# A change to a kernel

A Trainium2 kernel in raw Bass. Each change is traced through the code before it is run; then its result is given, and at the end why.

## The inputs

From the reference program:

~~~python
D_MODEL = 1024
BATCH = 1
SEQ = 512
DEPTH = 2
GRID_W = 64
CTX_LEN = 256
HEAD_DIM = 64
NA_HEADS = 6
NA_DIM = NA_HEADS * HEAD_DIM
NA_ROWS = 8
NA_COLS = 16
NA_QBLOCK = 16
NA_KSPAN = 32
HG_HEADS = 6
HG_DK = 64
HG_DV = 64
HG_DIM = HG_HEADS * HG_DV
HG_CHUNK = 64
CONV_DIM = 256
CONV_WIDTH = 3
MIX_DIM = NA_DIM + HG_DIM + CONV_DIM
N_EXPERTS = 16
EXPERT_DIM = 512
EC_CAPACITY_FACTOR = 2
ROPE_BASE = 10000.0
NORM_EPS = 1e-6
N_MOD = 6
N_A_LAYERS = DEPTH // 2
N_B_LAYERS = DEPTH - N_A_LAYERS
A_HEADS = D_MODEL // (2 * HEAD_DIM)
A_VDIM = 2 * HEAD_DIM
A_QK_WIDTH = A_HEADS * 2 * HEAD_DIM
A_V_WIDTH = A_HEADS * A_VDIM
B_HEADS = D_MODEL // HEAD_DIM
B_WIDTH = B_HEADS * HEAD_DIM
FFN_HIDDEN = 256 * ((8 * D_MODEL // 3 + 255) // 256)
BLOCK_Q = 128
NUM_BUCKETS = 32
MAX_DISTANCE = 128
N_MOD_2 = 9
EPS = 1e-6
_drawn_inputs = setup_inputs
def setup_inputs(seed=0):
    out = dict(first_inputs(seed))
    for name, value in second_inputs(seed + 1).items():
        if name != "x":
            out[name + "_2"] = value
    return out
def setup_inputs(seed=0):
    import zlib
    import numpy as np
    out = dict(_drawn_inputs(seed))
    spreads = {}
    factors = {'na_q_norm': 8.0,
     'na_k_norm': 8.0,
     'na_rpb': 6.395,
     'hg_norm': 3.269,
     'norm_g_2': 7.381,
     'a_lambda_2': 37.638,
     'a_subln_g_2': 25.517,
     'kv_ada_b_2': 7.976,
     'kv_norm_g_2': 8.0,
     'final_g_2': 8.079}
    for name, (base, spread) in spreads.items():
        noise = np.random.default_rng([zlib.crc32(name.encode()), seed]).standard_normal(out[name].shape)
        drawn = base * np.exp(spread * noise) if base else spread * noise
        out[name] = jnp.asarray(drawn.astype(out[name].dtype))
    for name, factor in factors.items():
        out[name] = (out[name] * factor).astype(out[name].dtype)
    return out
~~~

## The kernel

This version passes the check below. Parts that the changes do not touch are left out, as marked.

~~~python
from contextlib import ExitStack
import numpy as np
import concourse.bass as bass
from concourse import mybir
F32 = mybir.dt.float32
I32 = mybir.dt.int32
U32 = mybir.dt.uint32
F32R = mybir.dt.float32r
ALU = mybir.AluOpType
ACT = mybir.ActivationFunctionType
AX = mybir.AxisListType.X
P = 128
D = 1024
KT = D // P
NLAT, NCTX = 512, 256
NTOK = NLAT + NCTX
DEPTH = 2
NA_HEADS, DH = 6, 64
HEADS_PER_TILE = P // DH
NA_TILES = NA_HEADS // HEADS_PER_TILE
GRID_W, NA_ROWS, NA_COLS = 64, 8, 16
# ... lines 22 to 26 left out
CAP_LAT, CAP_CTX = 2 * NLAT // N_EXP, 2 * NCTX // N_EXP
N_MOD1, N_MOD2 = 6, 9
FFN = 2816
FT = FFN // P
# ... lines 31 to 36 left out
TILE = KT * P
# ... lines 38 to 40 left out
PT = {}
# ... lines 42 to 44 left out
T_Q, T_K, T_HQ, T_F, T_G = PT[Q0], PT[K0], PT[HQ0], PT[FF0], PT[G0]
N_PT = len(PT)
# ... lines 47 to 58 left out
PCOL, N_PARAM = param_columns()
# ... lines 60 to 66 left out
CCOL, N_CONST = const_columns()
# ... lines 68 to 96 left out
    inside = (kc >= first) & (kc < first + NA_COLS) & (r >= 0)
# ... lines 98 to 124 left out
FIRST = {}
_g = 0
for _name, _count in PLAN:
    FIRST[_name] = _g
# ... lines 129 to 135 left out
        self.sem = ctx.enter_context(nc.semaphore(name))
        self.count = 0
    def reserve(self, n):
        base = self.count
        self.count += n
        return base
def build(nc, wtile, wmod, wshift, conds, params, consts, rope, onehot, biases, x_in, out, dbg=None, dbg_name="X", upto=99, limit=10 ** 9):
    with ExitStack() as ctx:
# ... lines 144 to 149 left out
        X = sb_split("X", KT * NTOK)
        H = sb_split("H", 8192)
        ring = sb_split("ring", SLOTS * TILE)
        PB = sb_split("PB", 23552)
# ... lines 154 to 165 left out
        X_R, H_R, ring_R, PB_R, small_R = (nc.alloc_sbuf_tensor_at(f"{name}_r", [P, n], F32R, offset=byte) for name, (byte, n) in at_byte.items())
        psum = ctx.enter_context(nc.psum_tensor("psum", [P, 8 * 512], F32))
        bank = [psum[:, 512 * i:512 * i + 512] for i in range(8)]
        rel_once = nc.dram_tensor("rel_once", (A_HEADS, 1, REL_W), F32, kind="Internal").ap()
        rel_rows = nc.dram_tensor("rel_rows", (A_HEADS, P, REL_W), F32, kind="Internal").ap()
        x_save = nc.dram_tensor("x_save", (P, KT * NTOK), F32, kind="Internal").ap()
# ... lines 172 to 201 left out
        x_saved, x_loaded = sig("x_saved"), sig("x_loaded")
        rope_loaded, rope_moved, conv_moved = sig("rope_loaded"), sig("rope_moved"), sig("conv_moved")
        bias_loaded = [sig(f"bias_loaded{p}") for p in range(NA_TILES)]
        head_scaled = sig("head_scaled")
# ... lines 206 to 213 left out
        tile_normed, tile_high = sig("tile_normed"), sig("tile_high")
# ... lines 215 to 230 left out
        head_squared, head_summed, head_read, head_root = sig("head_squared"), sig("head_summed"), sig("head_read"), sig("head_root")
# ... lines 232 to 234 left out
        Hv = H[:, 0:KT * NTOK].rearrange("p (k t) -> p k t", k=KT)
        pt = lambda i, a=0, b=NTOK: PB[:, i * NTOK + a:i * NTOK + b]
        pr = lambda name, i=0, n=1: par[:, PCOL[name] + i:PCOL[name] + i + n]
        cn = lambda name, a, b: con[:, CCOL[name] + a:CCOL[name] + b]
        ident = cn("ident", 0, P)
        ones = cn("ones", 0, P)
        blk = cn("blk", 0, P)
        VN = PB[:, N_PT * NTOK:N_PT * NTOK + TT * NA_DIM].rearrange("p (t n) -> p t n", t=TT)
        VI = PB[:, N_PT * NTOK + TT * NA_DIM:N_PT * NTOK + 2 * TT * NA_DIM].rearrange("p (t n) -> p t n", t=TT)
        mcol = lambda which, i: mods[cur[0]][:, 72 * which + i:72 * which + i + 1]
# ... lines 245 to 256 left out
        def stage(flowing=False, **programs):
            start = {e: s.count for e, s in done.items()}
            for name, program in programs.items():
                def body(eng, name=name, program=program):
                    for other, s in done.items():
                        if not flowing and other != name and start[other] > seen[name].get(other, 0):
                            eng.wait_ge(s.sem, start[other])
                            seen[name][other] = start[other]
                    program(eng)
                    eng.drain().then_inc(done[name].sem, 1)
                {"tensor": block.tensor, "scalar": block.scalar, "vector": block.vector,
                 "gpsimd": block.gpsimd}[name](body)
                done[name].reserve(1)
# ... lines 270 to 273 left out
        V = lambda eng, ins: chain(eng, dve_step, ins)
# ... lines 275 to 351 left out
        def begin(squares):
# ... lines 353 to 363 left out
            def sca(eng):
# ... lines 365 to 379 left out
            def vec(eng):
# ... lines 381 to 412 left out
        class LoadedSquares:
# ... lines 414 to 418 left out
            def sca(self, eng, before_last):
# ... lines 420 to 427 left out
            def ten(self, eng):
# ... lines 429 to 471 left out
        WIDE = ((part(H, 0, NTOK), part(X, 0, NTOK)), (part(H_R, 0, NTOK), part(X_R, 0, NTOK)))
        SLIM = ((part(H, 0, NLAT), part(H, KT * NLAT, NLAT)), (part(H_R, 0, NLAT), part(H_R, KT * NLAT, NLAT)))
        OVER = ((part(PB, 0, NLAT), part(PB, KT * NLAT, NLAT)), (part(PB_R, 0, NLAT), part(PB_R, KT * NLAT, NLAT)))
        MIXED = ((part(PB, 0, NTOK), part(PB, KT * NTOK, NTOK)), (part(PB_R, 0, NTOK), part(PB_R, KT * NTOK, NTOK)))
# ... lines 476 to 481 left out
        class Squares:
            def __init__(self, updated, with_ctx, buffers, banks=(6, 7), last=(1, 1), by_part=False, freed=None, moved=None, taken=0):
# ... lines 484 to 487 left out
                order = [(k, w) for w in range(len(self.parts)) for k in range(KT)] if by_part else [(k, w) for k in range(KT) for w in range(len(self.parts))]
# ... lines 489 to 495 left out
            def sca(self, eng, before_last):
# ... lines 497 to 506 left out
            def one(self, eng, k, w):
                a, b, _ = self.parts[w]
# ... lines 509 to 512 left out
                src = Xv[:, k, a:b]
                if len(self.square(k, w).shape) == 3:
                    src = src.rearrange("p (x t) -> p x t", x=2)
                nc.scalar.activation(self.square(k, w), src, ACT.Square).then_inc(square_ready.sem, 1)
# ... lines 517 to 529 left out
            def ten(self, eng):
# ... lines 531 to 540 left out
        def norm_modulate(weight, shift, scale, with_ctx, squares, split=None, temp=None, saved=None, weights=None, flowing=True, loads=None, emitted=None):
            parts = token_parts(with_ctx)
# ... lines 543 to 545 left out
            highs, normed = (tile_high.reserve(KT), tile_normed.reserve(KT)) if split else (0, 0)
            at = temp if split else (lambda k, a, b: Hv[:, k, a:b])
            def ten(eng):
                if squares is not None:
                    squares.ten(eng)
            def vec(eng):
# ... lines 552 to 568 left out
                for k in range(KT if split else 0):
                    eng.wait_ge(tile_high.sem, highs + k + 1)
# ... lines 571 to 573 left out
                    ins.then_inc(tile_normed.sem, 1)
# ... lines 575 to 578 left out
            def sca(eng):
                if squares is not None:
                    squares.sca(eng, split_first)
                    eng.wait_ge(squares_summed.sem, squares.b_sum + 1)
                    inverse_root(eng, [(rb[:, a:b], bank[squares.banks[w]][:, 0:b - a]) for a, b, w in parts], rb[:, 0:end], D).then_inc(root_ready.sem, 1)
                else:
                    split_first(eng)
                for k in range(KT if shift is not None else 0):
# ... lines 587 to 590 left out
                    if split:
                        ins.then_inc(tile_high.sem, 1)
# ... lines 593 to 599 left out
            stage(flowing=flowing, tensor=ten, vector=vec, scalar=sca, gpsimd=poo)
            return highs, normed
        def lines(T, at, n, width):
            return [T[:, at + i * width:at + (i + 1) * width] for i in range(n)]
# ... lines 604 to 623 stand in the diff
            hi0, lo0 = high_ready.reserve(n), low_ready.reserve(n)
            def split_high(eng, j):
                filled(eng, g0 + j)
                if j >= ahead:
                    eng.wait_ge(tile_used, g0 + j - ahead + 1)
                elif settled is not None:
                    eng.wait_ge(tile_used, settled)
                nc.scalar.copy(high(j), slot(g0 + j)).then_inc(high_ready.sem, 1)
            def split_low(eng, j):
                eng.wait_ge(high_ready.sem, hi0 + j + 1)
                nc.vector.tensor_tensor(low(g0 + j), slot(g0 + j), high(j).bitcast(F32), ALU.subtract).then_inc(low_ready.sem, 1)
            def passes(eng, j):
                eng.wait_ge(high_ready.sem, hi0 + j + 1)
                yield high(j), (0, 1)
                eng.wait_ge(low_ready.sem, lo0 + j + 1)
                yield low(g0 + j), (0,)
            def halves(eng, j):
                eng.wait_ge(high_ready.sem, hi0 + j + 1)
                eng.wait_ge(low_ready.sem, lo0 + j + 1)
                return high(j), low(g0 + j)
            return split_high, split_low, passes, halves
        def project(name, first, n, src, dest, with_ctx, scale=1.0, weights=None, normed=None, beside=None, form=None, loads=None, needs=None, inside=None, more=0, early=None):
            g0 = FIRST[name] + first
# ... lines 647 to 651 left out
            split_high, split_low, passes, _ = weights or weight_parts(g0, n)
            if inside is not None:
                inside.follow(lambda j: fa + j + 1, lambda j: fv + n_ctx[j] + 1)
            def ten(eng):
# ... lines 656 to 675 left out
            def sca(eng):
                for j in range(0 if weights else 2):
                    split_high(eng, j)
                for j in range(n):
# ... lines 680 to 683 left out
                    eng.wait_ge(tile_used, g0 + j + 1)
# ... lines 685 to 693 left out
            def vec(eng):
                for j in range(0 if weights else 2):
                    split_low(eng, j)
                for j in range(n):
                    if j + 2 < n + more:
                        split_low(eng, j + 2)
                    if on_dve[j]:
                        eng.wait_ge(tile_used, g0 + j + 1)
                        nc.vector.tensor_scalar(dest(j, 1), bank[2 * (j % 2) + 1][:, 0:NCTX], form(j)[1], None, ALU.mult).then_inc(dve_freed.sem, 1)
# ... lines 703 to 710 left out
            def fetch(eng):
                if early is not None:
                    early(eng)
                else:
                    eng.wait_ge(tile_normed.sem, normed[1] + 1)
# ... lines 716 to 718 left out
        def project_rows(name, first, groups, width, src, dest, n_tok, weights, freed, beside=None, inside=None):
            g0 = FIRST[name] + first
            n = 4 * groups
            fa = act_freed.reserve(n_tok * groups)
            split_high, split_low, passes, _ = weights
            ob = lambda c, t: (n_tok * c + t) % 8
            before = lambda c, t: n_tok * c + t - 8
            def ten(eng):
# ... lines 727 to 752 left out
            def sca(eng):
                for j in range(n):
# ... lines 755 to 760 left out
                    if j % 4 == 3:
                        eng.wait_ge(tile_used, g0 + j + 1)
                        if inside is not None and j == n - 1:
                            inside.move(eng)
                        for t in range(n_tok):
                            nc.scalar.copy(dest(j // 4, t), bank[ob(j // 4, t)][:, 0:width]).then_inc(act_freed.sem, 1)
# ... lines 767 to 769 left out
            def vec(eng):
                for j in range(n):
                    if j >= 2:
                        split_low(eng, first + j)
                    if beside is not None and j == 1:
                        beside.magnitude(eng)
                    if beside is not None and j == 4:
                        beside.running(eng)
                    if inside is not None and j in (4, 5, 6):
# ... lines 779 to 791 stand in the diff
            turned = lambda k: bank[4 + k % 4]
            def ten(eng):
                for k in range(KT if rows else 0):
                    if k >= 4:
                        eng.wait_ge(tile_normed.sem, normed[1] + k - 3)
# ... lines 797 to 803 stand in the diff
                        last = len(x_parts) == 1
                        for k in range(KT):
                            for x in x_parts:
                                for a, e, w in parts:
                                    mm = nc.tensor.matmul(bank[2 * (j % 2) + w][:, 0:e - a], w_part[:, k * P:(k + 1) * P], parts_at[1][x](k, a, e),
# ... lines 809 to 817 stand in the diff
                    else:
                        ins = nc.scalar.copy(parts_at[1][0](k, 0, end), src[:, k, 0:end])
                    ins.then_inc(tile_high.sem, 1)
                for j in range(2, KT):
# ... lines 822 to 830 stand in the diff
                        ins = nc.vector.scalar_tensor_tensor(parts_at[1][1](k, 0, end), turned(k), rows[1], high, ALU.mult, ALU.subtract)
                    else:
                        ins = nc.vector.tensor_tensor(parts_at[1][1](k, 0, end), src[:, k, 0:end], high, ALU.subtract)
                    ins.then_inc(tile_normed.sem, 1)
                if loaded_x is not None:
                    eng.wait_ge(x_loaded.sem, loaded_x)
                for j in range(KT):
                    if j + 2 < KT:
                        split_low(eng, j + 2)
                    eng.wait_ge(tile_used, g0 + j + 1)
                    for a, e, w in parts:
# ... lines 842 to 848 stand in the diff
                self.end = NTOK if need_ctx else NLAT
                self.items = [(T_Q + i, pr("qn", l), token_parts(need_ctx)) for i in range(3)] + [(T_K + i, pr("kn", l), token_parts(True)) for i in range(3)]
                self.n = len(self.items)
                self.b_sq, self.b_sum, self.b_read, self.b_root, self.b_sc = (z.reserve(self.n) for z in (head_squared, head_summed, head_read, head_root, head_scaled))
                self.rope, self.moved, self.conv = rope_loaded.reserve(16) + 16, rope_moved.reserve(128) + 128, conv_moved.reserve(16) + 16
# ... lines 854 to 859 left out
            def ten(self, eng, j):
# ... lines 861 to 863 left out
                eng.wait_ge(head_squared.sem, self.b_sq + i + 1)
                if i:
                    eng.wait_ge(head_read.sem, self.b_read + i)
                for a, b, w in self.items[i][2]:
                    mm = nc.tensor.matmul(bank[4 + w][:, 0:b - a], blk, self.work(i)[:, a:b], start=True, stop=True)
                mm.then_inc(head_summed.sem, 1)
            def sca(self, eng, j):
# ... lines 871 to 874 left out
                eng.wait_ge(head_summed.sem, self.b_sum + i + 1)
                for a, b, w in self.items[i][2]:
                    ins = nc.scalar.activation(work[:, a:b], bank[4 + w][:, 0:b - a], ACT.Ln, bias=cn("eps", 0, 1), scale=1.0 / DH)
                ins.then_inc(head_read.sem, 1)
                eng.wait_ge(head_read.sem, self.b_read + i + 1)
                nc.scalar.activation(work[:, 0:end], work[:, 0:end], ACT.Exp, scale=-0.5).then_inc(head_root.sem, 1)
            def squares(self, eng, j):
# ... lines 882 to 884 left out
                tile, _, parts = self.items[i]
# ... lines 886 to 889 left out
                if i >= 2:
                    eng.wait_ge(head_scaled.sem, self.b_sc + i - 1)
                if self.l == 0 and i == 1:
                    eng.wait_ge(rel_saved.sem, 16)
                nc.scalar.activation(self.work(i)[:, 0:end], pt(tile, 0, end), ACT.Square).then_inc(head_squared.sem, 1)
            def vec(self, eng, j):
# ... lines 896 to 900 left out
                tile, weight, parts = self.items[i]
                end = parts[-1][1]
                eng.wait_ge(head_root.sem, self.b_root + i + 1)
                nc.vector.scalar_tensor_tensor(pt(tile, 0, end), pt(tile, 0, end), weight, self.work(i)[:, 0:end], ALU.mult, ALU.mult).then_inc(head_scaled.sem, 1)
            def conv_step(self, eng, i, step):
# ... lines 906 to 908 left out
                parts = token_parts(end == NTOK)
# ... lines 910 to 926 left out
            def banks_free(self, eng):
                eng.wait_ge(head_read.sem, self.b_read + self.n)
            def more_free(self, eng):
                eng.wait_ge(mod_used.sem, self.mods_done)
            def fetch(self, eng):
                eng.wait_ge(head_scaled.sem, self.b_sc + self.n)
# ... lines 933 to 963 left out
        def attention(units, S, ET, stats, sc_sets, odd_on_act=False, outputs=None):
# ... lines 965 to 980 left out
            scale = lambda u: small[:, u % 2 * P:(u % 2 + 1) * P]
# ... lines 982 to 985 left out
            def ten(eng):
# ... lines 987 to 1036 left out
            def sca(eng):
# ... lines 1038 to 1062 left out
                for u in range(n):
                    context_scores(u + 1)
                    for r, tiles in enumerate(rounds(u)):
                        if r % 2 == 0 or odd_on_act:
# ... lines 1067 to 1070 left out
                            nc.scalar.copy(ET[u % 2][:, tiles[0] * P:(tiles[-1] + 1) * P], bank[tb[r % 2]][:, 0:len(tiles) * P]).then_inc(copied_.sem, 1)
# ... lines 1072 to 1080 left out
            def vec(eng):
# ... lines 1082 to 1130 left out
        def neighbourhood(l):
            units = []
            for pair in range(NA_TILES):
                for j in range(NLAT // P):
                    halves = [slice(64 * o, 64 * o + 64) for o in range(2)]
# ... lines 1136 to 1142 left out
                    units.append(dict(
# ... lines 1144 to 1147 left out
                        pv=lambda m, t, pair=pair: VN[:, t, (2 * pair + m) * DH:(2 * pair + m + 1) * DH], out=None, dst=Hv[:, pair, j * P:(j + 1) * P]))
            return units
        def context_attention():
            units = []
            for pair in range(NA_TILES):
                for j in range(NCTX // P):
                    base = (T_Q + pair) * NTOK + NLAT + j * P
                    kbase = (T_K + pair) * NTOK + NLAT
                    units.append(dict(
                        nk=NCTX, width=DH,
                        qk=[(o, 0, NCTX, PB[64 * o:64 * o + 64, base:base + P], PB[64 * o:64 * o + 64, kbase:kbase + NCTX]) for o in range(2)],
                        pre=lambda eng, S, bs: nc.vector.tensor_scalar(S, two_banks(bs, NCTX), DH ** -0.5, None, ALU.mult), pre_a=None,
# ... lines 1160 to 1166 stand in the diff
            lbcol = lambda c: lbc[:, c:c + 1]
            lbneg = lambda c: lbc[:, 6 + c:7 + c]
            NC = TT
            cells = [(d, i) for d in range(2) for i in range(3)]
# ... lines 1171 to 1175 left out
            query = lambda k: piece(pt(T_HQ + cells[of(k)][1]), k)
# ... lines 1177 to 1192 left out
            halves = (64, 32, 16)
            by = lambda ap, n: ap.rearrange("p (c t) -> p c t", t=n)
            side = lambda ap, m, z: by(ap, 2 * halves[m])[:, :, z * halves[m]:(z + 1) * halves[m]]
            order = [[4, 5, 0, 1, 2, 3], [5, 4, 3, 2, 1, 0]]
# ... lines 1197 to 1207 left out
            b_ex, b_de, b_ce = expo_ready.reserve(4 * NPIECE), decay_ready.reserve(5 * NPIECE), cell_ready.reserve(NPIECE)
            b_sr, b_bc, b_pr, b_or, b_oc = (z.reserve(nw) for z in (scores_ready, between_copied, probs_ready, out_ready, out_copied))
            b_kt, b_kc, b_su, b_st = (z.reserve(nl) for z in (probsT_ready, probsT_copied, sums_ready, state_ready))
            b_cl = between_cleared.reserve(2)
# ... lines 1212 to 1217 stand in the diff
            between = lambda u, o: bank[2 * (upto_w[u] % 2) + o][:, 0:P]
            within = lambda u, o: bank[2 * (upto_w[u] % 2) + o][:, P:2 * P]
            pair_of = lambda x, a: psum[:, 1024 * (x % 2):1024 * (x % 2) + 1024].rearrange("p (o t) -> p o t", o=2)[:, :, a:a + P]
# ... lines 1221 to 1223 left out
            def ten(eng):
                def scores(u):
# ... lines 1226 to 1230 left out
                    if wanted[u]:
# ... lines 1232 to 1237 left out
                        for m, half in enumerate(halves):
                            lv = levels(c)[m]
                            keys = padded(c) if m == 2 else lv
                            for base in range(0, P, 2 * half):
                                kb, qb = base + half * d, base + half * (1 - d)
                                row, rows = (kb, half) if m < 2 else (base, 2 * half)
# ... lines 1244 to 1269 left out
                def output(u):
# ... lines 1271 to 1279 left out
                    for o in range(2):
                        mm = nc.tensor.matmul(outb(u)[64 * o:64 * o + 64, 0:P], VI[:, ch, (2 * i + o) * DH:(2 * i + o + 1) * DH],
                                              acc(u)[:, o * P:(o + 1) * P], start=True, stop=(v == 0))
                    for o in range(2 if v else 0):
# ... lines 1284 to 1310 stand in the diff
                    A(eng, nc.scalar.activation(key, raw, ACT.Abs))
                    nc.scalar.activation(key, key, ACT.Exp, scale=-1.0).then_inc(act_step.sem, 1)
                    act_step.reserve(1)
                    return act_step.count
                def logarithm(k, at):
                    key = piece(kk(of(k)), k)
                    eng.wait_ge(act_step.sem, at)
                    nc.scalar.activation(key, key, ACT.Ln, bias=one).then_inc(gate_log.sem, 1)
                def complement(k):
# ... lines 1320 to 1323 left out
                    nc.scalar.activation(key, key, ACT.Exp, scale=-1.0).then_inc(gate_sig.sem, 1)
                def bounded(k):
                    low = piece(lf(of(k)), k)
                    eng.wait_ge(gate_bound.sem, b_gb + k + 1)
                    nc.scalar.activation(low, low, ACT.Ln).then_inc(gate_full.sem, 1)
                def level_decay(k, m):
# ... lines 1330 to 1335 left out
                    nc.scalar.activation(side(wide, m, d), side(lv, m, d), ACT.Exp, scale=-1.0).then_inc(decay_ready.sem, 1)
                def near_decay(k):
# ... lines 1338 to 1340 left out
                    nc.scalar.activation(q, q, ACT.Exp).then_inc(decay_ready.sem, 1)
                def far_decay(k):
# ... lines 1343 to 1351 left out
                    nc.scalar.activation(scan, scan, ACT.Exp, scale=-1.0 if d else 1.0).then_inc(decay_ready.sem, 1)
                def keys(u):
                    if leads[u]:
# ... lines 1355 to 1358 left out
                        nc.scalar.copy(keysT(u), bank[4][:, 0:P]).then_inc(probsT_copied.sem, 1)
                def copy_between(u):
                    if wanted[u]:
# ... lines 1362 to 1365 left out
                        nc.scalar.copy(acc(u).rearrange("p (o t) -> p o t", o=2), pair_of(x, 0)).then_inc(between_copied.sem, 1)
                def take(u):
                    c, v, ch, d, i = units[u]
                    if wanted[u] and d == 0:
                        eng.wait_ge(out_ready.sem, b_or + upto_w[u] + 1)
# ... lines 1371 to 1385 stand in the diff
                logarithm(1, magnitude(1))
                complement(0)
                if l:
# ... lines 1389 to 1396 left out
                begun = magnitude(2)
                keys(0)
                copy_between(0)
                for u in range(n):
# ... lines 1401 to 1417 left out
                    if (c, v) == (0, 2):
                        begun = magnitude(3)
# ... lines 1420 to 1435 left out
                    if (c, v) == (4, 5):
                        reload(eng)
                    if (c, v) in HEAD_SQUARE:
# ... lines 1439 to 1447 stand in the diff
                    eng.wait_ge(gate_log.sem, b_gl + k + 1)
                    V(eng, nc.vector.scalar_tensor_tensor(low, raw, 0.0, key, ALU.min, ALU.subtract))
                    nc.vector.tensor_tensor(key, raw, low, ALU.subtract).then_inc(gate_key.sem, 1)
# ... lines 1451 to 1467 left out
                def level_shift(k, m):
# ... lines 1469 to 1472 left out
                    nc.vector.tensor_tensor(by(piece(levels(c)[m], k), 2 * half), v, ref, ALU.subtract).then_inc(expo_ready.sem, 1)
# ... lines 1474 to 1517 left out
                def advance(u):
# ... lines 1519 to 1524 left out
                    if v == 0:
                        ins = nc.vector.tensor_copy(state[1], bank[6][:, 0:DH])
                    else:
                        eng.wait_ge(state_ready.sem, b_st + upto_l[u])
                        ins = nc.vector.scalar_tensor_tensor(state[(v + 1) % 2], state[v % 2], decay(d, i, ch), bank[6][:, 0:DH], ALU.mult, ALU.add)
                    ins.then_inc(state_ready.sem, 1)
# ... lines 1531 to 1538 stand in the diff
                pad(1)
                V(eng, nc.vector.memset(carry, 1.0))
                V(eng, nc.vector.memset(by(carry, P)[:, :, 0:1], 0.0))
                low_log(0)
# ... lines 1543 to 1556 left out
                for u in range(n):
# ... lines 1558 to 1594 left out
                        if far and l:
                            bounds(k + 1)
                        far_product(k)
                    if v == 5 and far:
# ... lines 1599 to 1607 stand in the diff
            ROWS = CAP_LAT + CAP_CTX
            M = ROWS if with_ctx else CAP_LAT
            PAIRS, QUADS = N_EXP * CAP_LAT // P, N_EXP * CAP_CTX // P
            CTX0 = 32
            OUTL = PB[:, 0:PAIRS * D].rearrange("p (e n) -> p e n", e=PAIRS)
            OUTC = PB[:, PAIRS * D:(PAIRS + QUADS) * D].rearrange("p (e n) -> p e n", e=QUADS)
            OUTL_R = PB_R[:, 0:PAIRS * D].rearrange("p (e n) -> p e n", e=PAIRS)
            OUTC_R = PB_R[:, PAIRS * D:(PAIRS + QUADS) * D].rearrange("p (e n) -> p e n", e=QUADS)
            high_at = (PAIRS + QUADS) * D
            rows_at = high_at + 2 * TILE
# ... lines 1618 to 1633 left out
            g0 = FIRST[f"exp_{l}"]
            n_tiles = 12 * N_EXP
            AHEAD = 4
# ... lines 1637 to 1639 left out
            split_high, split_low, passes, _ = weight_parts(g0, n_tiles, lambda j: high[j % AHEAD], AHEAD)
# ... lines 1641 to 1663 left out
            def ten(eng):
# ... lines 1665 to 1766 left out
            def sca(eng):
# ... lines 1768 to 1778 left out
                def put(e):
# ... lines 1780 to 1782 left out
                    for s in range(2):
                        ins = nc.scalar.activation(OUTL[r, e // 2, 512 * s:512 * s + 512], bank[6 + s][0:CAP_LAT, :], ACT.Copy, scale=gate_of[0:CAP_LAT, e:e + 1])
                        if with_ctx:
                            ins = nc.scalar.activation(OUTC[rc, e // 4, 512 * s:512 * s + 512], bank[6 + s][CAP_LAT:ROWS, :], ACT.Copy,
                                                       scale=gate_of[CAP_LAT:ROWS, e:e + 1])
# ... lines 1788 to 1816 left out
            def vec(eng):
# ... lines 1818 to 1903 left out
        def swiglu(l, s, gate, weights, normed, squares, beside=None, freed=None):
# ... lines 1905 to 1969 left out
                def out(j):
                    eng.wait_ge(tile_used, tile_out(j))
                    nc.vector.scalar_tensor_tensor(Xv[:, j, 0:NLAT], bank[4 + j % 2][:, :], coef[:, 16 + j:17 + j], Xv[:, j, 0:NLAT],
                                                   ALU.mult, ALU.add).then_inc(dve_freed.sem, 1)
# ... lines 1974 to 2001 left out
        def differential(weights, normed, taken):
# ... lines 2003 to 2006 left out
            for h in range(A_HEADS):
                for j in range(4):
                    nk = (j + 1) * P
                    far = max(0, nk - 2 * P)
                    def pre(eng, S, bs, h=h, nk=nk, far=far):
# ... lines 2012 to 2015 left out
                        bias = BT2[:, h, 2 * P - (nk - far):2 * P].unsqueeze(1).broadcast_to([P, 2, nk - far])
                        return nc.vector.scalar_tensor_tensor(S[:, :, far:nk], two_banks(bs, nk)[:, :, far:nk], DH ** -0.5, bias, ALU.mult, ALU.add)
                    def out(eng, o, r, h=h, j=j):
                        dst = OTOK[:, j, h * P:(h + 1) * P]
                        V(eng, nc.vector.tensor_scalar(dst, o[:, 1, :], r[:, 1:2], LAMBDA, ALU.mult, ALU.mult))
                        return nc.vector.scalar_tensor_tensor(dst, o[:, 0, :], r[:, 0:1], dst, ALU.mult, ALU.add)
# ... lines 2022 to 2085 left out
        def shared_kv(squares):
            weights = weight_parts(FIRST["kvw"], 16, settled=FIRST["kvw"] - 1)
            normed = norm_modulate(pr("kv_g", 0, 8), 72, 80, False, squares, SLIM, SLIM_TEMP, None, weights)
            freed = project("kvw", 0, 8, SLIM, lambda j, w: KV[:, j * NLAT:(j + 1) * NLAT], no_ctx(8), weights=weights, normed=normed, inside=Forget, more=2)
            project_rows("kvw", 8, 2, 512, SLIM, lambda c, t: KV[:, 4096 + t * D + 512 * c:4096 + t * D + 512 * c + 512], 4, weights, freed, Forget)
        class Forget:
# ... lines 2092 to 2095 left out
            def ten(eng, j):
# ... lines 2097 to 2099 left out
            def sca(eng, j):
                if j == 2:
                    nc.scalar.copy(Forget.high, pr("fgate_w", 0, 176)).then_inc(forget_high.sem, 1)
            def vec(eng, j):
# ... lines 2104 to 2119 left out
            def logarithm(eng):
                eng.wait_ge(forget_taken.sem, 1)
                A(eng, nc.scalar.activation(Forget.t1, Forget.t1, ACT.Exp))
                nc.scalar.activation(Forget.t1, Forget.t1, ACT.Ln, bias=con[0:B_HEADS, CCOL["ones"]:CCOL["ones"] + 1]).then_inc(forget_log.sem, 1)
# ... lines 2124 to 2174 left out
        for l in range(DEPTH):
            need_ctx = l < DEPTH - 1
            cur[0] = l
            if upto <= 1: break
            if l:
                saved = x_saved.reserve(32) + 32
                cond_in = cond_loaded.reserve(16) + 16
                def keep(eng, k, w):
                    if w == 1 and k in (3, 7):
                        cols = slice((k - 3) * NTOK, (k + 1) * NTOK)
                        eng.dma_start(x_save[:, cols], X[:, cols]).then_inc(x_saved.sem, 16)
                    if w == 1 and k == 7:
                        eng.dma_start(PB[:, N_PT * NTOK:N_PT * NTOK + 3 * D], cond_save.broadcast_to([P, 3 * D])).then_inc(cond_loaded.sem, 16)
# ... lines 2188 to 2192 left out
            normed = norm_modulate(pr("norm1", 8 * l, 8), 0, 8, True, squares, WIDE, WIDE_TEMP, saved if l else None, weights, loads=None if l else squares.loads)
# ... lines 2194 to 2199 left out
            besides = [
                (Modulation([("mod1_0", 16, 32, 0, 0, 2), ("mod1_1", 0, 16, 1, 0, 2)], MOD_WIN, COND, N_PT),
                 [(0, 2, 16, 32, pr("b_mod", 16, 32)), (1, 2, 0, 16, pr("b_mod", 48, 16))]) if l == 0 else None,
                (Modulation([("mod1_1", 16, 32, 1, 0, 2), ("mod2_0", 0, 16, 0, 0, 1)], MOD_WIN, COND, N_PT, cond_in),
                 [(1, 2, 16, 32, pr("b_mod", 64, 32)), (0, 1, 0, 16, pr("ada_b", 0, 16))]) if l == 1 else None]
            n_ctx_free = {PT[i] for i in list(range(CB0, CB0 + 6)) + list(range(Q0, K0)) + list(range(G0, CB0))}
            inside = InputTiles(l, need_ctx, mod_used.count)
            freed = project(f"win_{l}", 0, N_PT, WIDE, dest(IN_ORDER), [need_ctx or j not in n_ctx_free for j in range(N_PT)],
                            weights=weights, normed=normed, beside=besides[l], inside=inside, more=2, early=None if l else lambda eng: eng.wait_ge(root_ready.sem, squares.b_root + 1),
                            form=lambda j: (ACT.Silu, 1.0) if j >= T_G else (ACT.Copy, DH ** -0.5 if T_HQ <= j < T_F else 1.0))
            if upto <= 3: break
            project_rows(f"win_{l}", N_PT, 2, NA_DIM, WIDE, lambda c, t: (VN, VI)[c][:, t, :], TT, weights, freed, None, inside)
            if upto <= 5: break
# ... lines 2213 to 2222 stand in the diff
            if upto <= 9: break
        if upto >= 20:
            for l in range(DEPTH):
                cur[0] = l
                if l == 1:
                    shared_kv(squares)
                    weights = swiglu_weights(l, 0)
                    normed = norm_modulate(pr("norm_g", 24 * l, 8), 0, 8, False, None, SLIM, SLIM_TEMP, None, weights, flowing=False)
                else:
# ... lines 2232 to 2237 left out
                    normed = norm_modulate(pr("norm_g", 24 * l, 8), 0, 8, False, squares, SLIM, SLIM_TEMP, None, weights)
# ... lines 2239 to 2241 left out
                swiglu(l, 0, 16, weights, normed, squares, first, (kv_saved.sem, 32) if l else None)
# ... lines 2243 to 2245 left out
                normed = norm_modulate(pr("norm_g", 24 * l + 8, 8), 24, 32, False, squares, SLIM, SLIM_TEMP, None, weights,
# ... lines 2247 to 2251 left out
                normed = norm_modulate(pr("norm_g", 24 * l + 16, 8), 48, 56, False, squares, SLIM, SLIM_TEMP, None, weights)
# ... lines 2253 to 2258 left out
            def store_tiles(eng):
                for k in range(0, KT, 2):
                    eng.wait_ge(norm_ready.sem, b_final + k + 2)
                    eng.dma_start(out[:, k:k + 2, :], Hv[:, k:k + 2, 0:NLAT]).then_inc(side_dma.sem, 16)
# ... lines 2263 to 2289 left out
def expert_tiles(gate, up, down):
    ins = [np.concatenate([row_tiles(g), row_tiles(u)]) for g, u in zip(gate, up)]
    outs = [w.reshape(4, P, TILE) for w in down]
    order = [ins[0]]
# ... lines 2294 to 2296 left out
def lay_out(inputs):
    a = {k: np.asarray(v) for k, v in inputs.items()}
    fam = {}
    for l in range(DEPTH):
# ... lines 2301 to 2306 left out
        for s in range(2):
            order = np.arange(2 * FT).reshape(2, FT).T.ravel()
# ... lines 2309 to 2347 left out
~~~

## The check

Each version is built for the chip and then run in the instruction-level simulator with its race detector on. The run must end, and the outputs must be finite and agree with the reference within bounds. A version can fail by a data race, a semaphore race, a deadlock, NaN or inf, wrong values, a read of memory that it has not written, or a refusal by the build. The simulator fills memory that was never written with NaN and refuses most reads of bytes that still belong to an earlier tile. The race detector takes semaphore waits and drains, with what follows from them, as order. Queue order serves between TensorE's matmuls and transposes, except in the row-tile case below; on another engine it does not order a compute instruction's write after an earlier compute instruction's read, whatever the distance. It also counts as data races, when nothing orders them, two engines on one PSUM bank and 32-partition quadrant, reads included; two matmuls from different row tiles of one tiling mode into one bank and quadrant; and two Pool instructions in which different Q7 cores both read or both write the same 16 partitions, the cores being counted from each operand's start partition. A wait on an engine's compute instruction covers its earlier compute instructions. Most reads of SBUF or PSUM bytes last written under another tensor's name are refused, padding included.

## Change 1, to the kernel above

~~~diff
--- before.py
+++ after.py
@@ -604,20 +604,22 @@
         SLIM_SQUARES = [[X[:, 0:KT * NTOK].rearrange("p (k t) -> p k t", k=KT)[:, a:a + 2, NLAT:NTOK] for a in (4, 6)]]
         SLIM_TEMP = part(H, KT * NLAT, NLAT)
         WIDE_TEMP = part(PB, 8 * NTOK, NTOK)
-        def first_pair(eng, weights, out, src, parts, normed):
+        def first_pair(eng, weights, out, src, parts, normed, order=range(KT), after=None):
             halves = [weights[3](eng, j) for j in range(2)]
-            for k in range(KT):
-                eng.wait_ge(tile_high.sem, normed[0] + k + 1)
+            for x, k in enumerate(order):
+                eng.wait_ge(tile_high.sem, normed[0] + x + 1)
                 for j in range(2):
                     for z in range(2):
                         for a, e, w in parts(j):
-                            nc.tensor.matmul(out(j, w)[:, 0:e - a], halves[j][z][:, k * P:(k + 1) * P], src[1][0](k, a, e), start=(k == 0 and z == 0), stop=False)
+                            nc.tensor.matmul(out(j, w)[:, 0:e - a], halves[j][z][:, k * P:(k + 1) * P], src[1][0](k, a, e), start=(x == 0 and z == 0), stop=False)
+                if after is not None:
+                    after(eng, x)
             for j in range(2):
-                for k in range(KT):
+                for x, k in enumerate(order):
                     if j == 0:
-                        eng.wait_ge(tile_normed.sem, normed[1] + k + 1)
+                        eng.wait_ge(tile_normed.sem, normed[1] + x + 1)
                     for a, e, w in parts(j):
-                        mm = nc.tensor.matmul(out(j, w)[:, 0:e - a], halves[j][0][:, k * P:(k + 1) * P], src[1][1](k, a, e), start=False, stop=(k == KT - 1))
+                        mm = nc.tensor.matmul(out(j, w)[:, 0:e - a], halves[j][0][:, k * P:(k + 1) * P], src[1][1](k, a, e), start=False, stop=(x == KT - 1))
                 mm.then_inc(tile_used, 1)
         def weight_parts(g0, n, high=lambda j: small_R[:, (j % 2) * TILE:(j % 2 + 1) * TILE], ahead=2, settled=None):
             low = lambda g: ring_R[:, (g % SLOTS) * TILE:(g % SLOTS + 1) * TILE]
@@ -779,13 +781,12 @@
                         inside.rotate(eng, 2 * j - 8)
                         inside.rotate(eng, 2 * j - 7)
             stage(flowing=True, tensor=ten, scalar=sca, vector=vec, **(dict(gpsimd=inside.fetch) if inside is not None else {}))
-        def residual(name, src, gate, with_ctx, parts_at, squares, loaded_x=None, rows=None):
+        def residual(name, src, gate, with_ctx, parts_at, squares, loaded_x=None, rows=None, begun=None):
             g0 = FIRST[name]
             fv = dve_freed.reserve(KT)
             squares.updated = lambda eng, k, w: eng.wait_ge(dve_freed.sem, fv + k + 1)
             parts = token_parts(with_ctx)
-            normed = tile_high.reserve(KT), tile_normed.reserve(KT)
-            weights = weight_parts(g0, KT)
+            normed, weights, order, after = begun or ((tile_high.reserve(KT), tile_normed.reserve(KT)), weight_parts(g0, KT), range(KT), None)
             split_high, split_low, passes, _ = weights
             end = NTOK if with_ctx else NLAT
             bt = out_turned.reserve(KT) if rows else 0
@@ -797,7 +798,7 @@
                     for t in range(4):
                         mm = nc.tensor.transpose(turned(k)[:, t * P:(t + 1) * P], rows[0](k, t), ident)
                     mm.then_inc(out_turned.sem, 1)
-                first_pair(eng, weights, lambda j, w: bank[2 * j + w], parts_at, lambda j: parts, normed)
+                first_pair(eng, weights, lambda j, w: bank[2 * j + w], parts_at, lambda j: parts, normed, order, after)
                 for j in range(2, KT):
                     eng.wait_ge(dve_freed.sem, fv + j - 1)
                     for w_part, x_parts in passes(eng, j):
@@ -809,9 +810,9 @@
                                                           start=(not last and k == 0 and x == 0), stop=(last and k == KT - 1))
                     mm.then_inc(tile_used, 1)
             def sca(eng):
-                split_high(eng, 0)
-                split_high(eng, 1)
-                for k in range(KT):
+                for j in range(0 if begun else 2):
+                    split_high(eng, j)
+                for k in range(0 if begun else KT):
                     if rows:
                         eng.wait_ge(out_turned.sem, bt + k + 1)
                         ins = nc.scalar.activation(parts_at[1][0](k, 0, end), turned(k), ACT.Copy, scale=rows[1])
@@ -822,9 +823,9 @@
                     split_high(eng, j)
                     squares.early(eng, j - 2)
             def vec(eng):
-                split_low(eng, 0)
-                split_low(eng, 1)
-                for k in range(KT):
+                for j in range(0 if begun else 2):
+                    split_low(eng, j)
+                for k in range(0 if begun else KT):
                     eng.wait_ge(tile_high.sem, normed[0] + k + 1)
                     high = parts_at[1][0](k, 0, end).bitcast(F32)
                     if rows:
@@ -842,7 +843,7 @@
                         ins = nc.vector.scalar_tensor_tensor(Xv[:, j, a:e], bank[2 * (j % 2) + w][:, 0:e - a], gate(w, j),
                                                              Xv[:, j, a:e], ALU.mult, ALU.add)
                     ins.then_inc(dve_freed.sem, 1)
-            stage(tensor=ten, scalar=sca, vector=vec)
+            stage(flowing=begun is not None, tensor=ten, scalar=sca, vector=vec)
         class InputTiles:
             def __init__(self, l, need_ctx, mods_done):
                 self.l, self.mods_done = l, mods_done
@@ -1160,7 +1161,7 @@
                         pv=lambda m, t, pair=pair: VN[:, NLAT // P + t, (2 * pair + m) * DH:(2 * pair + m + 1) * DH],
                         out=None, dst=Hv[:, pair, NLAT + j * P:NLAT + (j + 1) * P]))
             return units
-        def recurrence(l, need_ctx, moved, reload):
+        def recurrence(l, need_ctx, moved, reload, weights):
             KK = PB[:, 0:6 * NTOK]
             ZZ = PB[:, T_F * NTOK:(T_F + 6) * NTOK]
             one = cn("ones", 0, 1)
@@ -1212,6 +1213,12 @@
             heads = token_parts(need_ctx)
             b_hs, b_hm, b_hr, b_ht = head_squared.reserve(3), head_summed.reserve(3 * len(heads)), head_read.reserve(3 * len(heads)), head_root.reserve(3)
             last_tok = heads[-1][1]
+            b_hd = head_scaled.reserve(3)
+            normed = tile_high.reserve(KT), tile_normed.reserve(KT)
+            order_k = [0, 1, 2, 6, 7, 3, 4, 5]
+            head_work = lambda i, a, b: pt((15, 16, N_PT)[i], a, b)
+            TILE_HIGH = {(5, 0): (0,), (5, 1): (1,), (5, 2): (2, 6), (5, 3): (7, 3)}
+            TILE_LOW = {(5, 1): (0,), (5, 2): (1, 2), (5, 3): (6, 7), (5, 4): (3,)}
             HEAD_SQUARE = {(4, 2): 0, (5, 1): 1}
             HEAD_SUM = {(4, 4): (0, 0), (4, 5): (0, 1), (5, 2): (1, 0), (5, 3): (1, 1)}
             HEAD_APPLY = {(5, 0): 0, (5, 5): 1}
@@ -1284,27 +1291,28 @@
                         r = slice(64 * o, 64 * o + 64)
                         mm = nc.tensor.matmul(outb(u)[r, 0:P], state[v % 2][r, :], qs(c)[r, tok(u)], start=False, stop=True)
                     mm.then_inc(out_ready.sem, 1)
-                def head_sum(i, w):
-                    x = len(heads) * i + w
-                    a, b, _ = heads[w]
-                    if w == 0:
-                        eng.wait_ge(head_squared.sem, b_hs + i + 1)
-                    if x:
-                        eng.wait_ge(head_read.sem, b_hr + x)
-                    nc.tensor.matmul(bank[7][:, 0:b - a], blk, pt(i, a, b), start=True, stop=True).then_inc(head_summed.sem, 1)
                 scores(0)
                 contribution(0)
                 for u in range(n):
                     c, v = units[u][0:2]
                     if (c, v) in HEAD_SUM and HEAD_SUM[c, v][1] < len(heads):
-                        head_sum(*HEAD_SUM[c, v])
+                        head_sum_in(eng, *HEAD_SUM[c, v])
                     if u + 1 < n:
                         scores(u + 1)
                     output(u)
                     if u + 1 < n:
                         contribution(u + 1)
-                for w in range(len(heads)):
-                    head_sum(2, w)
+            def close(eng, x):
+                if 1 <= x < 1 + len(heads):
+                    head_sum_in(eng, 2, x - 1)
+            def head_sum_in(eng, i, w):
+                x = len(heads) * i + w
+                a, b, _ = heads[w]
+                if w == 0:
+                    eng.wait_ge(head_squared.sem, b_hs + i + 1)
+                if x:
+                    eng.wait_ge(head_read.sem, b_hr + x)
+                nc.tensor.matmul(bank[7][:, 0:b - a], blk, head_work(i, a, b), start=True, stop=True).then_inc(head_summed.sem, 1)
             def sca(eng):
                 def magnitude(k):
                     key, raw = piece(kk(of(k)), k), piece(zz(of(k)), k)
@@ -1371,15 +1379,19 @@
                         nc.scalar.copy(Hv[:, 3 + i, tok(u)], outb(u)[:, 0:P]).then_inc(out_copied.sem, 1)
                 def head_square(i):
                     eng.wait_ge(out_copied.sem, b_oc + upto_w[(4 + i) * NC])
-                    nc.scalar.activation(pt(i, 0, last_tok), Hv[:, 3 + i, 0:last_tok], ACT.Square).then_inc(head_squared.sem, 1)
+                    nc.scalar.activation(head_work(i, 0, last_tok), Hv[:, 3 + i, 0:last_tok], ACT.Square).then_inc(head_squared.sem, 1)
                 def head_log(i, w):
                     x = len(heads) * i + w
                     a, b, _ = heads[w]
                     eng.wait_ge(head_summed.sem, b_hm + x + 1)
-                    nc.scalar.activation(pt(i, a, b), bank[7][:, 0:b - a], ACT.Ln, bias=cn("eps", 0, 1), scale=1.0 / DH).then_inc(head_read.sem, 1)
+                    nc.scalar.activation(head_work(i, a, b), bank[7][:, 0:b - a], ACT.Ln, bias=cn("eps", 0, 1), scale=1.0 / DH).then_inc(head_read.sem, 1)
                     if w == len(heads) - 1:
                         eng.wait_ge(head_read.sem, b_hr + x + 1)
-                        nc.scalar.activation(pt(i, 0, last_tok), pt(i, 0, last_tok), ACT.Exp, scale=-0.5).then_inc(head_root.sem, 1)
+                        nc.scalar.activation(head_work(i, 0, last_tok), head_work(i, 0, last_tok), ACT.Exp, scale=-0.5).then_inc(head_root.sem, 1)
+                def make_high(k):
+                    if 3 <= k < 6:
+                        eng.wait_ge(head_scaled.sem, b_hd + k - 2)
+                    nc.scalar.copy(MIXED[1][0](k, 0, last_tok), Hv[:, k, 0:last_tok]).then_inc(tile_high.sem, 1)
                 nc.scalar.preload_act_table_set(LOG_EXP)
                 eng.wait_ge(conv_moved.sem, moved)
                 logarithm(0, magnitude(0))
@@ -1439,9 +1451,15 @@
                         head_square(HEAD_SQUARE[c, v])
                     if (c, v) in HEAD_SUM and HEAD_SUM[c, v][1] < len(heads):
                         head_log(*HEAD_SUM[c, v])
+                    for k in TILE_HIGH.get((c, v), ()):
+                        make_high(k)
+                    if (c, v) in ((5, 4), (5, 5)):
+                        weights[0](eng, v - 4)
+                make_high(4)
                 head_square(2)
                 for w in range(len(heads)):
                     head_log(2, w)
+                make_high(5)
             def vec(eng):
                 def low_log(k):
                     key, raw, low = (piece(tile(of(k)), k) for tile in (kk, zz, lf))
@@ -1531,8 +1549,13 @@
                 def head_apply(i):
                     eng.wait_ge(head_root.sem, b_ht + i + 1)
                     tile = Hv[:, 3 + i, 0:last_tok]
-                    V(eng, nc.vector.scalar_tensor_tensor(tile, tile, pr("hgn", l), pt(i, 0, last_tok), ALU.mult, ALU.mult))
-                    nc.vector.tensor_tensor(tile, tile, pt(T_G + i, 0, last_tok), ALU.mult)
+                    V(eng, nc.vector.scalar_tensor_tensor(tile, tile, pr("hgn", l), head_work(i, 0, last_tok), ALU.mult, ALU.mult))
+                    nc.vector.tensor_tensor(tile, tile, pt(T_G + i, 0, last_tok), ALU.mult).then_inc(head_scaled.sem, 1)
+                def tile_low(k):
+                    eng.wait_ge(tile_high.sem, normed[0] + order_k.index(k) + 1)
+                    if 3 <= k < 6:
+                        eng.wait_ge(head_scaled.sem, b_hd + k - 2)
+                    nc.vector.tensor_tensor(MIXED[1][1](k, 0, last_tok), Hv[:, k, 0:last_tok], MIXED[1][0](k, 0, last_tok).bitcast(F32), ALU.subtract).then_inc(tile_normed.sem, 1)
                 for x in range(2):
                     nc.vector.memset(pair_of(x, 0), 0.0)
                 pad(0)
@@ -1599,9 +1622,17 @@
                         running(k + 1)
                     if (c, v) in HEAD_APPLY:
                         head_apply(HEAD_APPLY[c, v])
+                    for k in TILE_LOW.get((c, v), ()):
+                        tile_low(k)
+                    if (c, v) == (5, 5):
+                        weights[1](eng, 0)
                 take(n - 1)
+                weights[1](eng, 1)
+                tile_low(4)
                 head_apply(2)
+                tile_low(5)
             stage(tensor=ten, scalar=sca, vector=vec)
+            return normed, weights, order_k, close
         def experts(l, with_ctx, b_no):
             parts = token_parts(with_ctx)
             ntt = TT if with_ctx else NLAT // P
@@ -2213,10 +2244,11 @@
             attention(neighbourhood(l) + (context_attention() if need_ctx else []), SN, EN, rb[:, 0:256], [(0, 1, 2, 3)])
             back = x_loaded.reserve(16) + 16
             if upto <= 6: break
-            recurrence(l, need_ctx, inside.conv, lambda eng, l=l: eng.dma_start(X[:, :], x_save if l else x_in).then_inc(x_loaded.sem, 16))
+            weights = weight_parts(FIRST[f"wout_{l}"], KT, lambda j: PB_R[:, 17 * NTOK + (j % 2) * TILE:17 * NTOK + (j % 2 + 1) * TILE])
+            begun = recurrence(l, need_ctx, inside.conv, lambda eng, l=l: eng.dma_start(X[:, :], x_save if l else x_in).then_inc(x_loaded.sem, 16), weights)
             if upto <= 7: break
-            squares = Squares(None, need_ctx, [lines(PB, 12288, 2, NLAT), lines(PB, 13312, 2, NCTX)], taken=KT - 2)
-            residual(f"wout_{l}", Hv, lambda w, j: mcol(w, 16 + j), need_ctx, MIXED, squares, back)
+            squares = Squares(None, need_ctx, [lines(PB, N_PT * NTOK, 2, NLAT), lines(PB, N_PT * NTOK + 2 * NLAT, 2, NCTX)], taken=KT - 2)
+            residual(f"wout_{l}", Hv, lambda w, j: mcol(w, 16 + j), need_ctx, MIXED, squares, back, begun=begun)
             if upto <= 8: break
             norm_modulate(pr("norm2", 8 * l, 8), 24, 32, need_ctx, squares, emitted=tile_out)
             updated = experts(l, need_ctx, tile_out.reserve(KT))
~~~

### Trace

1. Hunks in order.
- `first_pair` gains `order` and `after`; the waits and the start/stop flags count position x instead of k.
- `residual` gains `begun`, which supplies semaphore bases, weights, order and hook. Its split and tile loops are skipped, and its stage becomes flowing.
- `recurrence` takes `weights` and reserves `head_scaled` (3), `tile_high` (8) and `tile_normed` (8). It adds `order_k`, `head_work`, `TILE_HIGH` and `TILE_LOW`.
- The third head's bank 7 sums move from the end of the recurrence's `ten` to `close`, which `first_pair` calls.
- `sca` gains `make_high` and two `split_high` calls. `vec` gains `tile_low`, two `split_low` calls and an increment of `head_scaled`.
- The main loop puts the wout highs in PB_R from column 17*768 = 13056, and moves the squares buffers from 12288 to N_PT*NTOK.

2. Accumulation flags. For order [0,1,2,6,7,3,4,5], x = 0 with z = 0 starts each of the banks `2 * j + w`, and the stop falls at x = 7, k = 5. Each bank gets one start. Callers without `order` have x == k, so nothing changes for them. The weight slice, the high and the low all use k, so the products pair up correctly.

3. Do increments match positions? `sca` emits highs 0 at (5,0), 1 at (5,1), 2 and 6 at (5,2), 7 and 3 at (5,3), then 4 and 5. That is `order_k`. `vec` emits lows 0 at (5,1), 1 and 2 at (5,2), 6 and 7 at (5,3), 3 at (5,4), then 4 and 5: the same order. `tile_low(6)` waits for base+4, and index(6)+1 is 4. Each semaphore has one producing engine for these bases.

4. Is the normalised head present when it is copied? `make_high(3)` waits for `b_hd + 1`, posted by `head_apply(0)` in vec (5,0). `make_high(4)` waits for +2, posted by `head_apply(1)` in (5,5), and `make_high(5)` waits for +3. The increment is on the second multiply, which is the final value. `tile_low` waits on its own engine's `head_scaled`, which covers the same-engine read after write that the Trainium skill's VectorE page warns about.

5. Can the ending deadlock? ACT runs `make_high(4)`, `head_square(2)`, `head_log(2,0)`, `head_log(2,1)`, `make_high(5)`. PE first takes both weight halves: highs from sca (5,4) and (5,5), lows from vec (5,5) and after `take(n - 1)`. Neither needs the third head. At x = 0 it needs high 0. After x = 1 it calls `head_sum_in(2,0)`, needing `head_squared` +3, which ACT posts without more PE work. After x = 2 it does (2,1), needing `head_read` +5 from `head_log(2,0)`. Only x = 7 needs high 5, after both sums. For layer 1 `len(heads)` is 1 and only x = 1 sums; the index is 2, with two reads before it. DVE's `tile_low(4)` precedes `head_apply(2)` and needs only high 4, whose head is applied already at (5,5). There is no cycle.

6. Inner waits. Vec (5,3) waits for high 7, which sca emits after `head_log(1,1)`. PE performs that sum at the top of its (5,3), after the read from sca (5,2). Vec's tile work stands at the tail of its printed iteration. The omitted middle could hold a crossed wait, but the printed neighbours show none. Layer 1 skips (5,3)'s sum on both engines by the same `< len(heads)` test.

7. PB columns. VN and VI take 2304 each, and the six-tile groups are consistent with N_PT = 24: 18432 + 4608 = 23040, within 23552. MIXED high is tiles 0 to 7 and low is tiles 8 to 15. `head_work(0)` is tile 15, which low 7 overwrites at (5,3). Is its last reader finished? `head_apply(0)` at (5,0) reads it through `V(...)`, which chains before the gate multiply; the later increment and wait on `head_scaled` also cover it. ACT and PE uses precede `head_root`. Tile 16 serves head 1 and is no MIXED tile. The weight highs occupy 13056 to 15104, starting exactly at tile 17, so they do not touch tile 16. Head 2 uses 18432 to 19200.

8. Are tiles 0 to 4, 6 to 11, 14 and 17 to 19 dead in cell 5? KK tile c belongs to an earlier cell for 0 to 4, and high 5 is written only after the third head's sums. The maps for `levels`, `qs`, `lf` and `padded` are left out, so this cannot be closed for tiles 6 to 11 and 14 to 19. The input pieces run ahead of the units: `magnitude(3)` is at (0,2). The query of the last cell is therefore probably consumed by (5,2), before low 6 at (5,3). This stays a residual risk, with no conflict shown.

9. Does the flowing stage expose PSUM? `first_pair` writes banks 0 to 3. These were `between` and `within`, read by ACT's `copy_between` and by DVE's masking. The last `output` consumes `acc`, the product of those reads, and PE does it before the residual; its waits are in omitted lines, but the data cannot be used without them. Keys use bank 4, state bank 6, heads bank 7. The place of `outb` is not printed; its concurrent reader in `take(n - 1)` would matter only within banks 0 to 3, which the two scores pairs fill. Bank 7's matmul follows a `head_read` wait. Later squares in banks 6 and 7 follow `square_ready`, which follows DVE updates and ACT's head reads.

10. Other buffers. Squares at 18432 overlap head 2's work tile. Their first write waits on `dve_freed`, after DVE's `head_apply(2)`. Their span ends at 18432 + 1536 = 19968. For j >= 2 a wout high waits for `g0 + j - ahead + 1`, so a half is not overwritten early. The expert highs start at 12 * 1024 = 12288 and overlap the wout highs. Before them ACT waits for `squares_summed` in `norm_modulate`, which follows the last DVE update and hence the last `tile_used`. X updates still wait for `x_loaded`, independent of the removed stage barrier.

11. Names and operands. Highs and lows are written and read through PB_R, with `.bitcast(F32)` for the subtraction, and weight highs likewise. Head work is PB throughout. No GpSimd operand touches PSUM. `close` and `head_sum_in` are defined before `stage` runs the bodies. The default tuple in `residual` keeps the `rows` caller unchanged.

12. Weighing. Semaphores, orders and flags agree. The riskiest new access is low 7 on tile 15, closed by the chained `head_apply(0)` and its `head_scaled` increment. The remaining doubt is hidden liveness of cell 5's work tiles. The forecast is a pass.

Verdict before the run: it passes the check (chance of passing: 76 in 100).

### Result

The version passed the check. It also gave the right result on a Trainium2 chip.

## Why change 1 passed

A near version read memory that it had not written, or went out of bounds:

~~~text
RuntimeError: Attempt to read data for sbuf tensor PB (id: 9) accessed memory that's potentially conflicting with
  - PB_r_52 (line 166, 
~~~

From that version to this one:

~~~diff
--- before.py
+++ after.py
@@ -1556,5 +1556,5 @@
                     if 3 <= k < 6:
                         eng.wait_ge(head_scaled.sem, b_hd + k - 2)
-                    nc.vector.tensor_tensor(MIXED[1][1](k, 0, last_tok), Hv[:, k, 0:last_tok], MIXED[0][0](k, 0, last_tok), ALU.subtract).then_inc(tile_normed.sem, 1)
+                    nc.vector.tensor_tensor(MIXED[1][1](k, 0, last_tok), Hv[:, k, 0:last_tok], MIXED[1][0](k, 0, last_tok).bitcast(F32), ALU.subtract).then_inc(tile_normed.sem, 1)
                 for x in range(2):
                     nc.vector.memset(pair_of(x, 0), 0.0)
~~~

The rule comes from the message and the check's text: most reads of bytes last written under one tensor's name are refused under another's. `PB` and `PB_R` are two names for the same SBUF bytes. The new `make_high` writes the high half with `nc.scalar.copy(MIXED[1][0](k, 0, last_tok), ...)`, so under `PB_R`.

The near version's `tile_low` read that half as `MIXED[0][0]`, which is `part(PB, 0, NTOK)`. That is the same place under the name PB, and the message says a read of `PB` conflicts with `PB_r_52`. It names no instruction, but that operand is the only differing line. This version reads `MIXED[1][0](k, 0, last_tok).bitcast(F32)`: same name, viewed as F32. The kernel already did so in `residual`, with `parts_at[1][0](k, 0, end).bitcast(F32)`, which the moved code replaces.

The order of the handover rests on `eng.wait_ge(tile_high.sem, normed[0] + order_k.index(k) + 1)`: ACT posts highs 0, 1, 2, 6, 7, 3, 4, 5, exactly `order_k`. Highs 3 to 5 also wait for `head_scaled`, and `close` places the last sums after x = 1 and x = 2, before x = 7 needs high 5.

The trace in hindsight. The forecast was right. Step 11 decided it: highs and lows stay under PB_R, "with `.bitcast(F32)` for the subtraction"; steps 3 to 5 closed the order and deadlock.

Step 7 is false in "the later increment and wait on `head_scaled` also cover it". `tile_low(7)` waits only for `normed[0] + 5`; ACT's first `head_scaled` wait, in `make_high(3)`, comes after high 7. The chained multiply is what the printed lines show protecting tile 15, and step 12 repeats the slip.

Steps 6, 8, 9 and 10 rest partly on left-out lines. The pass settles the liveness doubt of step 8 for the simulator; the chip's right result agrees with it but proves no ordering.

To carry over. When a split into high and low halves is moved to another place in a kernel with two names for one SBUF region, check that each read uses the name of the last write, and that semaphore positions follow the new order.
